# A change to a kernel

A Trainium2 kernel in Tile. Each change is traced through the code before it is run; then its result is given, and at the end why.

## The inputs

From the reference program:

~~~python
D_MODEL = 1024
BATCH = 1
SEQ = 256
DEPTH = 2
GRID_W = 64
CTX_LEN = 256
HEAD_DIM = 64
NA_HEADS = 4
WIN_H = 8
WIN_W = 16
GQA_Q_HEADS = 8
GQA_KV_HEADS = 2
GQA_GROUP = GQA_Q_HEADS // GQA_KV_HEADS
MLA_HEADS = 4
MLA_Q_RANK = 256
MLA_KV_RANK = 128
MLA_NOPE_DIM = 64
MLA_ROPE_DIM = 32
MLA_V_DIM = 64
ROPE_THETA = 10000.0
Q_BLOCK = 128
N_BRANCHES = 3
FFN_DIM = 2816
N_EXPERTS = 8
TOP_K = 2
EXPERT_DIM = 2816
EXPERT_ROW_BLOCK = 256
NORM_EPS = 1e-6
N_DENSE = (DEPTH + 1) // 2
N_MOE = DEPTH // 2
NA_WIDTH = NA_HEADS * HEAD_DIM
GQA_WIDTH = GQA_Q_HEADS * HEAD_DIM
MLA_WIDTH = MLA_HEADS * MLA_V_DIM
KV_SIZES = (NA_WIDTH, NA_WIDTH, GQA_KV_HEADS * HEAD_DIM, GQA_KV_HEADS * HEAD_DIM, MLA_KV_RANK, MLA_ROPE_DIM)
Q_SIZES = (NA_WIDTH, GQA_WIDTH, MLA_Q_RANK)
KV_WIDTH = sum(KV_SIZES)
Q_WIDTH = sum(Q_SIZES)
GATE_WIDTH = N_BRANCHES * D_MODEL
IN_WIDTH = KV_WIDTH + Q_WIDTH + GATE_WIDTH
NA_SCALE = HEAD_DIM ** -0.5
GQA_SCALE = HEAD_DIM ** -0.5
~~~

The reference program's inputs, by name, type and shape:

~~~text
x: float32 [1, 256, 1024]
c: float32 [1, 1024]
ctx: float32 [1, 256, 1024]
c_ctx: float32 [1024]
w_ada: float32 [2, 1024, 6144]
b_ada: float32 [2, 6144]
norm_mix: float32 [2, 1024]
norm_ffn: float32 [2, 1024]
w_in: float32 [2, 1024, 5024]
q_norm_gqa: float32 [2, 64]
k_norm_gqa: float32 [2, 64]
q_lora_norm: float32 [2, 256]
kv_lora_norm: float32 [2, 128]
w_uq: float32 [2, 256, 384]
w_ukv: float32 [2, 128, 512]
rpb: float32 [2, 4, 15, 31]
w_o_na: float32 [2, 256, 1024]
w_o_gqa: float32 [2, 512, 1024]
w_o_mla: float32 [2, 256, 1024]
w_out: float32 [2, 1024, 1024]
w_ffn_gu: float32 [1, 1024, 5632]
w_ffn_dn: float32 [1, 2816, 1024]
w_router: float32 [1, 1024, 8]
w_moe_gu: float32 [1, 8, 1024, 5632]
w_moe_dn: float32 [1, 8, 2816, 1024]
norm_final: float32 [1024]
~~~

## The kernel

This version passes the check below. Parts that the changes do not touch are left out, as marked.

~~~python
from contextlib import ExitStack, contextmanager
import numpy as np
import concourse.bass as bass
import concourse.tile as tile
from concourse import mybir
from concourse.bass import ds
FT = mybir.dt.float32
F16 = mybir.dt.float16
I32 = mybir.dt.int32
AF = mybir.ActivationFunctionType
OP = mybir.AluOpType
AX = mybir.AxisListType
PSUM = bass.MemoryType.PSUM
D = 1024
KD = 8
NTOK = 512
NLAT = 256
FF = 2816
NF = 22
NE = 8
CAP = 96
VW = 416
WS = 2.0 ** 10
AS = 2.0 ** 3
PSC = 2.0 ** 10
US = 1.0 / (WS * AS)
EPS = 1e-6
MASKED = -1e30
MAGIC = float(0x5F1FFFF9)
NEWTON, NEWTON_A = 0.703952253, 2.38924456
CST_W = {}
def _blocks(w):
    k, n = w.shape
    return w.reshape(k // 128, 128, n).transpose(1, 0, 2)
def _chunk_tile(w, col_lists):
    return np.concatenate([_blocks(w[:, c]).reshape(128, -1) for c in col_lists], axis=1)
def _perm():
    return [np.concatenate([np.arange(64) + 64 * c, np.arange(64) + 64 * (4 + c)]) for c in range(4)]
# ... lines 39 to 79 left out
ORDER_IN = ["ckv_kg", "kna", "qna", "v0", "v1", "cq", "qg0", "qg1", "g0_0", "g0_1", "g0_2", "g0_3", "up", "wo0"]
def tile_width(name):
    if name in ("v0", "v1"):
        return 4 * VW
    if name == "up":
        return 1536
    if name.startswith("gw"):
        return 1536 if name[2] == "1" else 1280
    if name.startswith("dn"):
        return 1408
    return 2048
def stream_names(i):
    n = list(ORDER_IN) + [f"gw{b}_{d}" for b in (1, 2) for d in range(8)]
    n += [f"wout{j}" for j in range(4)]
    if i == 0:
        n += [f"gu{f}" for f in range(NF)] + [f"dn{d}_{s}" for d in range(8) for s in range(2)]
    return n
def offsets(names):
    o, off = {}, 0
    for n in names:
        o[n] = off
        off += 128 * tile_width(n)
    return o, off
def rope_tables():
    rows = (np.arange(NLAT) // 64).astype(np.float32)
    cols = (np.arange(NLAT) % 64).astype(np.float32)
    def ang(half):
        n = half // 2
        inv = np.power(np.float32(10000.0), -np.arange(n, dtype=np.float32) / np.float32(n)).astype(np.float32)
        return np.concatenate([rows[:, None] * inv, cols[:, None] * inv], axis=-1).T.astype(np.float32)
    a = ang(32)
    cosg = np.tile(np.cos(a), (4, 1)).astype(np.float32)
    sing = np.tile(np.sin(a), (4, 1)).astype(np.float32)
# ... lines 113 to 121 left out
def const_mats():
# ... lines 123 to 132 left out
    tri = np.tile((np.arange(8)[None, :] < np.arange(8)[:, None]).astype(np.float32).reshape(1, 64), (128, 1))
    slot = np.tile(np.arange(128, dtype=np.float32)[None], (128, 1))
# ... lines 135 to 138 left out
CM = {}
# ... lines 140 to 143 left out
CM_W = _o
CV = {}
# ... lines 146 to 150 left out
CV_W = _o
def vectors(c, c_ctx, b_ada, norm_mix, norm_ffn, norm_final, q_norm, k_norm, q_lora, kv_lora):
    col = lambda v: v.reshape(-1, 128).T
    parts = [np.stack([col(c[0]), col(c_ctx)], axis=2).reshape(128, 16)]
    parts += [col(b_ada[0]), col(b_ada[1]), col(norm_mix[0]), col(norm_mix[1]), col(norm_ffn[0]), col(norm_ffn[1]),
              col(norm_final)]
    for v in (q_norm, k_norm):
        for i in range(2):
            parts.append(np.concatenate([v[i], v[i]])[:, None])
    parts += [col(q_lora[0]), col(q_lora[1]), col(kv_lora[0]), col(kv_lora[1])]
    return np.concatenate(parts, axis=1)
def na_bias(rpb):
    q = np.arange(NLAT)
    r, j = q // 64, q % 64
    col0 = np.clip(j - 8, 0, 48)
    dr = r[None, :] - r[:, None] + 7
    dc = np.clip(j[None, :] - j[:, None], -15, 15) + 15
    inside = (j[None, :] >= col0[:, None]) & (j[None, :] < col0[:, None] + 16)
    b = np.where(inside[None, None], rpb[:, :, dr, dc], np.float32(MASKED))
    return np.ascontiguousarray(b.reshape(2, 4, 2, 128, 256).transpose(3, 0, 2, 1, 4))
def moe_tiles(w_gu, w_dn, w_router):
    g = w_gu.reshape(NE, KD, 128, 2, NF, 128)
    g = g.transpose(0, 4, 2, 3, 1, 5).reshape(NE, NF, 128, 2048)
    d = w_dn.reshape(NE, 22, 128, 2, 512).transpose(0, 3, 1, 2, 4).reshape(NE, 11, 4, 128, 512)
    d = d.transpose(0, 1, 3, 2, 4).reshape(NE, 11, 128, 2048)
    return np.concatenate([g, d], axis=1).reshape(-1), np.ascontiguousarray(_blocks(w_router)).reshape(128, 64)
# ... lines 177 to 198 left out
def trunk(tc, A, out):
    nc = tc.nc
    V, S, T, G = nc.vector, nc.scalar, nc.tensor, nc.gpsimd
    cnt = [0]
    def nm(p="t"):
        cnt[0] += 1
        return f"{p}{cnt[0]}"
    def mul(o, a, b):
        V.tensor_tensor(o, a, b, op=OP.mult)
    def add(o, a, b):
        V.tensor_tensor(o, a, b, op=OP.add)
    def stt(o, a, s, b, op0=OP.mult, op1=OP.mult, **kw):
        return V.scalar_tensor_tensor(o, a, s, b, op0=op0, op1=op1, **kw)
    def split(hi, lo, src, scale):
        h = S.activation(hi, src, AF.Copy, scale=scale)
        return h, stt(lo, src, scale, hi, OP.mult, OP.subtract)
    p0 = tc.alloc_tile_pool(name="p0", bufs=1)
    st = tc.alloc_tile_pool(name="st", bufs=1)
    pp = tc.alloc_tile_pool(name="pp", bufs=1, space=PSUM)
    def psum(tag, bufs):
        return lambda shape=(128, 512), dt=FT: pp.tile(list(shape), dt, tag=tag, bufs=bufs, name=nm("p" + tag))
    pa, pg, pb = psum("a", 4), psum("g", 2), psum("b", 2)
    def dram(name, off, w):
        src = A[name]
        return bass.AP(tensor=src.tensor, offset=src.offset + off, ap=[[w, 128], [1, w]])
    RAW, WB = 4, 3
# ... lines 225 to 227 left out
    issued = [None]
    def take(kind, slots):
        order = [g for g in slots for _ in range(g[2])]
        g = order[turn[kind] % len(order)]
        turn[kind] += 1
        return g
    def new_raw():
        pool, tag, n = take("raw", raw_slots)
        return pool.tile([128, 2048], FT, tag=tag, bufs=n, name=nm("raw"))
    def load_raw(name, off, w=2048):
        raw = new_raw()
        nc.sync.dma_start(raw[:, :w], dram(name, off, w))
        return raw
    def load_w(name, off, w=2048):
        return split_w(load_raw(name, off, w), w)
    def new_parts():
        pool, tag, n = take("wb", wb_slots)
        return [pool.tile([128, 2048], F16, tag=tag + h, bufs=n, name=nm("w" + h)) for h in "hl"]
    @contextmanager
    def behind(*instructions):
        with ExitStack() as stack:
            for i in instructions:
                stack.enter_context(tc.issue_after(i.ins))
            yield
    def split_w(raw, w, parts=None, step=1024):
        if parts is None:
            parts = new_parts()
        hi, lo = parts
        for a in range(0, w, step):
            b = min(w, a + step)
            issued[0] = split(hi[:, a:b], lo[:, a:b], raw[:, a:b], WS)
        return hi, lo
    def prod(ps, sh, sl, mh, ml, first, last):
        T.matmul(ps, sh, mh, start=first, stop=False)
        T.matmul(ps, sh, ml, start=False, stop=False)
        T.matmul(ps, sl, mh, start=False, stop=last)
    def mm3(ps, terms):
        n = len(terms)
        for i, t in enumerate(terms):
            prod(ps, *t, i == 0, i == n - 1)
    vec = p0.tile([128, CV_W], FT, name="vec")
    nc.scalar.dma_start(vec, A["vec"])
    cmat = p0.tile([128, CM_W], FT, name="cmat")
    nc.scalar.dma_start(cmat, A["cmat"])
    xT = p0.tile([128, KD, NTOK], FT, name="xT")
    for k in range(0, KD, 2):
        nc.sync.dma_start(xT[:, k:k + 2, :].rearrange("p a b -> p (a b)"), A["xt"][:, k * 512:(k + 2) * 512])
    ropet = p0.tile([128, 7 * 128], FT, name="ropet")
    rope = ropet[:, :768].rearrange("p (a b) -> p a b", a=3)
    rope_n = ropet[:, 768:].rearrange("p (t c) -> p t c", t=2)
    def cv(n):
        o, w = CV[n]
        return vec[:, o:o + w]
    def cm(n):
        o, w = CM[n]
        return cmat[:, o:o + w]
# ... lines 284 to 286 left out
    ident16 = p0.tile([128, 128], F16, name="ident16")
    V.tensor_copy(ident16, ident)
    cs = p0.tile([128, 8, 2], FT, name="cs")
    cst = p0.tile([128, 16], FT, name="cst")
# ... lines 291 to 294 left out
    c32 = p0.tile([128, 8, 32], FT, name="c32")
    G.memset(c32, 0.0)
    V.tensor_copy(c32[:, :, 0:2], cs)
    mod = [p0.tile([128, 48, 2], FT, name=f"mod{i}") for i in range(2)]
    am = p0.tile([128, 2, 2, 8, 2], FT, name="am")
    sm = p0.tile([128, 2, 2, 8, 2], FT, name="sm")
    rs_n = p0.tile([128, 3, 4], FT, name="rs_n")
    bscale = p0.tile([128, 128], FT, name="bscale")
    V.tensor_scalar(bscale, ident, 8.0 * AS * AS, None, op0=OP.mult)
    def late_consts():
        nc.sync.dma_start(ropet, A["rope"])
    def ada_tile(pool, cb, t):
        raw = load_raw("ada1", t * 128 * 2048)
        for j in range(2):
            ch = 2 * t + j
            for s in range(2):
                if s == 1 and ch >= 16:
                    continue
                scr = pool.tile([128, D], F16, tag="scr", bufs=1, name=nm("scr"))
                stt(scr, raw[:, j * D:(j + 1) * D], 0.5, cb[:, s, :], OP.mult, OP.mult,
                    accum_out=mod[1][:, ch, s:s + 1])
# ... lines 316 to 322 left out
        half, what = divmod(g, 3)
# ... lines 324 to 332 left out
    def ada0_sums(c):
        ps = pg()
        for s in range(2):
            w = load_raw("ada0", (2 * c + s) * 128 * 2048)
            for k in range(4):
                T.matmul(ps[32 * k:32 * k + 32], c32[:, 4 * s + k, :], w[:, 512 * k:512 * k + 512],
                         start=(s == 0), stop=(s == 1))
        row = st.tile([128, 512], FT, tag="sq", bufs=3, name=nm("row"))
        S.copy(row, ps)
        return row
    def ada0_cols(row, ch):
        pm = pb([128, 4, 2])
        for k in range(4):
            T.matmul(pm[:, k], row[:, 128 * k:128 * k + 128], cm("pick"), start=True, stop=True)
        m = mod[0][:, ch:ch + 4, :]
        add(m, pm, cv("b0")[:, ch:ch + 4, None].to_broadcast([128, 4, 2]))
        return m
    def first_mod(half):
        d = slice(4 * half, 4 * half + 4)
        rows = [ada0_sums(2 * half + j) for j in range(2)]
        m = ada0_cols(rows[0], 8 + 4 * half)
        u = am[:, 0, 0, d]
        V.tensor_scalar(u, m, 1.0, AS, op0=OP.add, op1=OP.mult)
        mul(u, u, cv("nm0")[:, d, None].to_broadcast([128, 4, 2]))
        m = ada0_cols(rows[1], 4 * half)
        V.tensor_scalar(sm[:, 0, 0, d], m, AS, None, op0=OP.mult)
    def ada0_jobs():
        q = []
        for c in range(4, 12):
            q.append(lambda c=c: ada0_cols(ada0_sums(c), 4 * c))
            if c % 2:
                q.append(lambda g=c // 2: ada_group(0, g))
        return q
    def ada1_jobs(pool):
        cb = pool.tile([128, 2, D], FT, name="cb")
        cbf = cb.rearrange("p a b -> p (a b)")
        def prep():
            nc.sync.dma_start(cbf, bass.AP(tensor=A["cc"].tensor, offset=A["cc"].offset, ap=[[0, 128], [1, 2 * D]]))
            t = new_raw()
            S.activation(t, cbf, AF.Tanh, scale=0.5)
            stt(cbf, t, 1.0, cbf, OP.add, OP.mult)
# ... lines 374 to 379 left out
    def rsqrt(y, v, t):
        V.tensor_scalar(t.bitcast(I32), v.bitcast(I32), 1, None, op0=OP.logical_shift_right)
        V.tensor_scalar(y.bitcast(I32), t.bitcast(I32), -1.0, MAGIC, op0=OP.mult, op1=OP.add)
        mul(t, y, y)
        stt(t, t, -0.375 * NEWTON, v, OP.mult, OP.mult)
        stt(y, t, 0.375 * NEWTON * NEWTON_A, y, OP.add, OP.mult)
        mul(t, y, y)
        stt(v, t, 64.0 / 9.0, v, OP.mult, OP.mult)
        stt(t, v, -10.0 / 3.0, v, OP.add, OP.mult)
        stt(y, t, 5.0, y, OP.add, OP.mult)
    class Norm:
        def __init__(self, i, half, parts):
            self.i, self.half, self.parts = i, half, parts
            self.o = 128 * parts[0][0]
            self.n = 128 * (parts[-1][1] - parts[0][0])
            self.acc, self.lastsq, self.pr = {}, {}, {}
            self.late = 0
        def square(self, p, k):
            t0, t1 = self.parts[p]
            n = 128 * (t1 - t0)
            if k == 0:
                self.acc[p] = st.tile([128, n], FT, tag="acc", bufs=2, name=nm("acc"))
                S.activation(self.acc[p], xT[:, 0, 128 * t0:128 * t1], AF.Square)
                return
            sq = st.tile([128, 512], FT, tag="sq", bufs=3, name=nm("sq"))[:, :n]
            S.activation(sq, xT[:, k, 128 * t0:128 * t1], AF.Square)
            if self.late and k > self.late:
                self.partial(p, sq, False, k == KD - 1)
                return
            if k < KD - 1:
                add(self.acc[p], self.acc[p], sq)
            else:
                self.lastsq[p] = sq
            if self.late and k == self.late:
                self.ps = [pg([128, 1]), pa([128, 1])]
                self.partial(p, self.acc[p], True, False)
        def stats(self, p):
            self.sums(p)
            self.spread(p)
        def partial(self, p, x, first, last):
            t0, t1 = self.parts[p]
            for t in range(t0, t1):
                c = slice(128 * (t - t0), 128 * (t - t0) + 128)
                T.matmul(self.ps[t - t0], x[:, c], e_one, start=first, stop=last)
# ... lines 424 to 437 left out
        def spread(self, p):
            t0, t1 = self.parts[p]
            pr = pb()
            for t in range(t0, t1):
                T.transpose(pr[:, (t - t0) * 128:(t - t0 + 1) * 128], rs_n[:, 1, t:t + 1].to_broadcast([128, 128]), ident)
            self.pr[p] = pr[:, :128 * (t1 - t0)]
        def alloc(self):
            self.hh = st.tile([128, KD, self.n], F16, name=nm("hh"), tag="hh", bufs=1)
            self.hl = st.tile([128, KD, self.n], F16, name=nm("hl"), tag="hl", bufs=1)
        def apply(self, p, ks=range(KD)):
            t0, t1 = self.parts[p]
            i, half = self.i, self.half
            for k in ks:
                u = st.tile([128, 512], FT, tag="sq", bufs=3, name=nm("hu"))
                for s in range(2):
# ... lines 453 to 459 left out
                    stt(self.hl[:, k, h], uu, sm[:, i, half, k, s:s + 1], self.hh[:, k, h], OP.add, OP.subtract)
    def group(nrm, jobs, ks=range(KD)):
        for k in ks:
            for ps, w, j, c in jobs:
                o = j * 1024 + k * 128
                c = slice(c.start - nrm.o, c.stop - nrm.o)
                prod(ps, w[0][:, o:o + 128], w[1][:, o:o + 128], nrm.hh[:, k, c], nrm.hl[:, k, c],
                     k == 0, k == KD - 1)
    CTX, LAT, ALL = slice(0, 256), slice(256, 512), slice(0, NTOK)
    def token_slice(nrm, p):
        t0, t1 = nrm.parts[p]
        return slice(128 * t0, 128 * t1)
    def residual(ps, d, c, gate, o=0):
        for s in range(2):
            a, b = max(c.start, 256 * (1 - s)), min(c.stop, 256 * (2 - s))
            if a < b:
                stt(xT[:, d, a:b], ps[:, a - o:b - o], gate(s), xT[:, d, a:b], OP.mult, OP.add)
    def start(pool, nrm):
        raw_slots.append((pool, "raw2", 8))
        offs, _ = offsets(stream_names(0))
# ... lines 480 to 489 left out
        jobs = [(p4[0], wa, 0, ALL), (p4[1], wa, 1, ALL), (p4[2], wb, 0, ALL), (p4[3], wb, 1, ALL)]
# ... lines 491 to 496 left out
    def mixer(pool, i, ada_q, nrm, nxt, first=None):
        last = i == 1
# ... lines 499 to 501 left out
        offs, _ = offsets(stream_names(i))
        NF_ = 8 if last else 8
        def ada(n):
            for _ in range(n):
                if ada_q:
                    ada_q.pop(0)()
        def W(name, n=0):
            r = load_w(f"ws{i}", offs[name], tile_width(name))
            ada(n)
            return r
        def ft(name="f"):
            return pool.tile([128, NTOK], FT, tag="f", bufs=NF_, name=nm(name))
        def hl_tile(p, n, name, full=False):
            tag, b = ("h", 36) if not last else (("h", 13) if full else ("hq", 24))
            w = NTOK if full else nq
            return (pool.tile([p, w], F16, tag=tag, bufs=b, name=nm(name)),
                    pool.tile([p, w], F16, tag=tag, bufs=b, name=nm(name)))
        def proj(w, j, c):
            ps = pg()[:, :c.stop - c.start]
            group(nrm, [(ps, w, j, c)])
            return ps
        def up_proj(ps, w, offs_, mov):
            mm3(ps, [(w[0][:, o:o + 128], w[1][:, o:o + 128], m[0], m[1]) for o, m in zip(offs_, mov)])
        macc = pool.tile([128, KD, nq], FT, name=nm("macc"), tag="macc")
# ... lines 526 to 538 left out
        t_q = range(2 if last else 0, 4)
        def keep(ps, c):
            r, q = ft("rq"), ft("sqq")
            S.activation(q[:, c], ps, AF.Square, scale=US)
            V.tensor_scalar(r[:, c], ps, US, None, op0=OP.mult)
            return r, q
        def inv_rms(tiles, sets):
            t0, nt, n = tiles[0], len(tiles), sum(x[1] for x in sets)
            ps = pb([128, nt, n])
            sv = pool.tile([128, 3, nt, n], FT, tag="sv", bufs=3, name=nm("sv"))
# ... lines 549 to 559 left out
        def bcast(rstd, tiles, s, two):
            ps = pb()
            if two:
                xp = ft("xp").rearrange("p (t a b) -> p t a b", t=4, a=2)[:, :len(tiles)]
                S.copy(xp, rstd[:, :, s:s + 2][:, :, :, None].to_broadcast([128, len(tiles), 2, 64]))
            for j, t in enumerate(tiles):
                src = xp[:, j].rearrange("p a b -> p (a b)") if two else rstd[:, j, s:s + 1].to_broadcast([128, 128])
                T.transpose(ps[:, t * 128:(t + 1) * 128], src, ident)
            return ps
        def normed(r, c, ps_r, g):
            stt(r[:, c], r[:, c], g, ps_r[:, c])
        def turned(dst, r, c):
            pr = pg()
            T.matmul(pr[:, :256], cm("rot"), r[:, LAT], start=True, stop=True)
            t2 = ft("rt")[:, :NLAT]
            mul(t2, pr[:, :256], rope[:, 1, :])
            mul(r[:, LAT], r[:, LAT], rope[:, 0, :])
            add(r[:, LAT], r[:, LAT], t2)
            split(dst[0], dst[1], r[:, c], AS)
        def rope32(dst, ps, cl, clat):
            tmp = ft("rt")[:, :NLAT]
            stt(tmp[64:96], ps[96:128, clat], US, rope[96:128, 2, :])
            stt(dst[64:96, clat], ps[64:96, clat], US, rope[64:96, 2, :])
            add(dst[64:96, clat], dst[64:96, clat], tmp[64:96])
            if cl is not None:
                S.activation(dst[64:96, cl], ps[64:96, cl], AF.Copy, scale=US)
# ... lines 586 to 595 left out
        def qna_proj(j):
            if j == 0:
                qna.append(W("qna"))
            k_ = qn2[j]
            ps = proj(qna[0], j, qs)
            split(k_[0], k_[1], ps, AS * US)
            qna.append(k_)
# ... lines 603 to 607 left out
        def head_bias(h):
            b = pool.tile([128, NTOK], FT, tag="b", bufs=4, name=nm("bias")) if last else ft("bias")
            b = b.rearrange("p (t k) -> p t k", t=2)
            src = A["bias"]
            nc.sync.dma_start(b, bass.AP(tensor=src.tensor, offset=src.offset + i * 2048 + h * 256,
                                         ap=[[4096, 128], [1024, 2], [1, 256]]))
            return b
        def load_biases(c):
            for a in range(2):
                biases[2 * c + a] = head_bias(2 * c + a)
        vh = pool.tile([128, 4, 640], F16, name=nm("vh"), tag="vh")
        vl = pool.tile([128, 4, 640], F16, name=nm("vl"), tag="vl")
        krn = pool.tile([128, 4, 32], FT, name=nm("krn"), tag="krn")
        krp = pool.tile([128, 4, 96], FT, name=nm("krp"), tag="krp")
        G.memset(krp, 0.0)
        w0, w1 = W("v0"), W("v1")
        def value(t):
            ps = pa()[:, :VW]
            ts_ = slice(t * 128, t * 128 + 128)
            terms = []
            for k in range(KD):
                ww, o = (w0, VW * k) if k < 4 else (w1, VW * (k - 4))
                terms.append((nrm.hh[:, k, ts_], nrm.hl[:, k, ts_], ww[0][:, o:o + VW], ww[1][:, o:o + VW]))
            mm3(ps, terms)
            split(vh[:, t, :384], vl[:, t, :384], ps[:, :384], AS * US)
            S.activation(krn[:, t] if t >= 2 else krp[:, t, 64:], ps[:, 384:], AF.Copy, scale=US)
# ... lines 634 to 647 left out
        def gate0(d):
            if d % 2 == 0:
                gw[0] = W(f"g0_{d // 2}")
            S.activation(macc[:, d], proj(gw[0], d % 2, qs), AF.Tanh, scale=0.5 * US)
        cnq, qg, km, qm = [], [], [], []
        class Latent:
            def __init__(self):
                self.r, self.q = [], []
            def proj(self):
                if not self.r:
                    self.w = W("cq")
                r, q = keep(proj(self.w, len(self.r), qs), qs)
                self.r.append(r)
                self.q.append(q)
            def sums(self):
                self.rstd = inv_rms(t_q, [(self.q, 1, 256)])
            def spread(self):
                ps = bcast(self.rstd, t_q, 0, 0)
                for j, r in enumerate(self.r):
                    h = hl_tile(128, nq, "cn")
                    stt(r[:, qs], r[:, qs], cv(f"ql{i}")[:, j:j + 1], ps[:, qs])
                    split(h[0], h[1], r[:, qs], AS)
                    cnq.append(h)
        class Grouped:
            def __init__(self, g):
                self.g, self.r, self.q = g, [], []
            def proj(self):
                if not self.r:
                    self.w = W(f"qg{self.g}")
                r, q = keep(proj(self.w, len(self.r), qs), qs)
                self.r.append(r)
                self.q.append(q)
            def sums(self):
                self.rstd = inv_rms(t_q, [([q], 2, 64) for q in self.q])
            def spread(self):
                for j in range(2):
                    normed(self.r[j], qs, bcast(self.rstd, t_q, 2 * j, 1), cv(f"qn{i}"))
            def turn(self):
                for r in self.r:
                    k_ = hl_tile(128, nq, "qg")
                    turned(k_, r, qs)
                    qg.append(k_)
# ... lines 690 to 705 left out
        def mla_keys(hp):
            ps = pg()
            up_proj(ps, gw[1], [1024 + 128 * hp], [cn0])
            for a in range(2):
                split(km[2 * hp + a][0][0:64], km[2 * hp + a][1][0:64], ps[64 * a:64 * a + 64], AS * US)
        def mla_query(h):
            ps = pg()
            up_proj(ps[:, :nq], gw[1], [512 * k + 128 * h for k in range(2)], cnq)
            split(qm[h][0][0:64], qm[h][1][0:64], ps[0:64, :nq], AS * US)
            r32 = ft("r32")
            rope32(r32, ps, None if last else CTX, slice(nq - 256, nq))
            split(qm[h][0][64:96], qm[h][1][64:96], r32[64:96, :nq], AS)
        def mla_values():
            for t in range(4):
                ps = pg()[:, :256]
                ts_ = slice(t * 128, t * 128 + 128)
                mm3(ps, [(cn0[0][:, ts_], cn0[1][:, ts_], gw[1][0][:, 1280:1536], gw[1][1][:, 1280:1536])])
                split(vh[:, t, 384:], vl[:, t, 384:], ps, AS * US)
# ... lines 724 to 728 left out
        def more_pairs():
            for c in range(4):
                pairs.append([(qg[c], 64 * a, kg, 64 * a, 64, 256 + 64 * a, 0.125, None) for a in range(2)] + [qg[c]])
            for c in range(2):
                pairs.append([(qm[2 * c + a], 0, km[2 * c + a], 0, 96, 384 + 128 * c + 64 * a, 96.0 ** -0.5, None)
                              for a in range(2)] + [ym[c]])
        def weights(hd, ps, lat_group):
            nk = 512 if lat_group else 256
            sc = hd[6] / (AS * AS)
            sml = pool.tile([128, 8], FT, tag="sml", bufs=6, name=nm("sml"))
            mx, nb, sums, rc = (sml[:, 2 * j:2 * j + 2] for j in range(4))
            P = [ft("P") for _ in range(2 if lat_group else 1)]
            P = [p[:] for p in P] if lat_group else [P[0][:, :256], P[0][:, 256:]]
# ... lines 742 to 751 left out
            pt = pool.tile([128, 2, 8, 128], F16, tag="pt", bufs=3, name=nm("pt"))
            for t in range(2):
                pn = pool.tile([128, 2, nk], F16, tag="pn", bufs=3, name=nm("pn"))
# ... lines 755 to 789 left out
        def merge0(d):
            if d == 0:
                gw[2] = W("wo0")
            ps = pg()[:, :nq]
            up_proj(ps, gw[2], [256 * d, 256 * d + 128], [p[2] for p in pairs[:2]])
            stt(macc[:, d], macc[:, d], 1.0, ps, OP.add, OP.mult)
# ... lines 796 to 812 left out
        def weave(us, dense):
            n, done = len(us), 0
            for u in range(n + 1):
# ... lines 816 to 821 left out
                for j, f in enumerate(jobs):
                    if u and j == len(jobs) // 2:
                        values(*us[u - 1])
                    f()
                if u and not jobs:
                    values(*us[u - 1])
                done = upto
        f = lambda fn, *a: lambda: fn(*a)
        cq, g0, g1 = Latent(), Grouped(0), Grouped(1)
        prep = [[cq.proj, cq.proj],
# ... lines 832 to 834 left out
                [mla_prep, f(gate0, 2)]]
        if not last:
            load_biases(0)
        weave(units(0, 2), prep)
# ... lines 839 to 848 left out
        def out_proj(ps, w, a, c):
            c = slice(c.start - q0, c.stop - q0)
            up_proj(ps, w, [a * 1024 + k * 128 for k in range(KD)], [(mh[k][:, c], ml[k][:, c]) for k in range(KD)])
        halves = [token_slice(nxt, p) for p in range(len(nxt.parts))]
        def out_chunk(w, d, c):
            ps = (pa if d % 2 else pg)()[:, :c.stop - c.start]
            out_proj(ps, w, d % 2, c)
            residual(ps, d, c, lambda s: mod[i][:, 16 + d, s:s + 1], c.start)
            for p, h in enumerate(halves):
                if c in (qs, h):
                    nxt.square(p, d)
        for j in range(2):
            w = W(f"wout{j}")
            for a in range(2):
                out_chunk(w, 2 * j + a, qs)
        w = [W("wout2"), W("wout3")]
        if last:
            presplit.append(split_w(load_raw("wm", 0), 2048, step=2048))
        for p, c in enumerate(halves):
            for d in range(4, 8):
                out_chunk(w[d // 2 - 2], d, c)
                if last and p == 1 and d > 4:
                    (nxt.spread, lambda q: (nxt.alloc(), nxt.apply(q, range(4))), lambda q: None)[d - 5](0)
            if p == 0:
                (nxt.sums if last else nxt.stats)(0)
        while ada_q:
            ada_q.pop(0)()
    def ffn(pool, ada_q, nrm, nxt):
        offs, _ = offsets(stream_names(0))
        def W(name):
            r = load_w("ws0", offs[name], tile_width(name))
            if ada_q and name not in ("gu0", "gu1", "gu2"):
                ada_q.pop(0)()
            return r
        dh = pool.tile([128, NF, NTOK], F16, name="dh")
        dl = pool.tile([128, NF, NTOK], F16, name="dl")
        def act(f, p_g, p_u):
            t = pool.tile([128, NTOK], FT, tag="ft", bufs=2, name=nm("ft"))
            S.activation(t, p_g, AF.Silu, scale=US)
            mul(t, t, p_u)
            split(dh[:, f], dl[:, f], t, US * AS)
        nrm.alloc()
        w2 = [W("gu0"), W("gu1")]
        p4 = [pa() for _ in range(4)]
        for p in range(2):
# ... lines 894 to 897 left out
            group(nrm, [(p4[2 * f + a][:, c], w2[f], a, c) for f in range(2) for a in range(2)])
        act(0, p4[0], p4[1])
        act(1, p4[2], p4[3])
        for f in range(2, NF):
            w = W(f"gu{f}")
            p_g, p_u = pa(), pa()
            group(nrm, [(p_g, w, 0, ALL)])
            group(nrm, [(p_u, w, 1, ALL)])
            act(f, p_g, p_u)
        for d in range(8):
            ws = [W(f"dn{d}_{s}") for s in range(2)]
            if d == 7:
                while ada_q:
                    ada_q.pop(0)()
            for c in ([ALL] if d < 7 else [token_slice(nxt, p) for p in range(2)]):
                ps = pg()[:, :c.stop - c.start]
                mm3(ps, [(ws[f // 11][0][:, 128 * (f % 11):128 * (f % 11) + 128],
                          ws[f // 11][1][:, 128 * (f % 11):128 * (f % 11) + 128], dh[:, f, c], dl[:, f, c])
                         for f in range(NF)])
                residual(ps, d, c, lambda s: mod[0][:, 40 + d, s:s + 1], c.start)
                for p in range(2):
                    if c == ALL or c == token_slice(nxt, p):
                        nxt.square(p, d)
                if d == 7 and c == CTX:
                    nxt.stats(0)
    n_m0 = Norm(0, 0, [(0, 4)])
# ... lines 924 to 926 left out
    with tc.tile_pool(name="s0", bufs=1, reuse_waits="tile") as pool:
        p4_0 = start(pool, n_m0)
    with tc.tile_pool(name="m0", bufs=1, reuse_waits="tile") as pool:
        mixer(pool, 0, ada0_jobs(), n_m0, n_f0, p4_0)
    with tc.tile_pool(name="f0", bufs=1, reuse_waits="tile") as pool:
        ffn(pool, ada1_jobs(pool), n_f0, n_m1)
    px = tc.alloc_tile_pool(name="px", bufs=1, reuse_waits="tile")
    presplit = []
    wrf = px.tile([128, 64], FT, name="wrf")
    nc.scalar.dma_start(wrf, A["wr"])
    wrh = px.tile([128, 64], F16, name="wrh")
    wrl = px.tile([128, 64], F16, name="wrl")
    split(wrh, wrl, wrf, WS)
    lower = px.tile([128, 128], F16, name="lower")
    V.tensor_copy(lower, cm("lower"))
    ones16 = px.tile([128, 128], F16, name="ones16")
    V.memset(ones16, 1.0)
    with tc.tile_pool(name="m1", bufs=1, reuse_waits="tile") as pool:
        mixer(pool, 1, [], n_m1, n_f1)
    py_ = tc.alloc_tile_pool(name="py", bufs=1, reuse_waits="tile")
    hn = [py_.tile([128, 2, D], F16, name=f"hn{j}") for j in range(2)]
    posm = py_.tile([128, 2, NE], FT, name="posm")
    wsel = py_.tile([128, 2, NE, 2], F16, name="wsel")
    cnti = px.tile([128, 1], I32, name="cnti")
    slot = cm("slot")
    def route(pool):
        nrm = n_f1
        hh, hl = nrm.hh, nrm.hl
        pl = pg([128, 2, 8])
        def logits(t):
            ts_ = slice(128 * t, 128 * t + 128)
            mm3(pl[:, t, :], [(hh[:, k, ts_], hl[:, k, ts_], wrh[:, 8 * k:8 * k + 8], wrl[:, 8 * k:8 * k + 8])
                              for k in range(KD)])
            pts = [pa([128, D], F16) for _ in range(2)]
            for pt, src in zip(pts, (hh, hl)):
                for k in range(KD):
                    T.transpose(pt[:, 128 * k:128 * k + 128], src[:, k, ts_], ident16)
            return pts
# ... lines 965 to 968 left out
        nrm.apply(1)
        with behind(nrm.end):
            for j in range(2):
                c = S.copy(hn[j][:, 0, :], pts[j])
        pts = logits(1)
        with behind(c):
            c = S.copy(hn[1][:, 1, :], pts[1])
        V.tensor_copy(hn[0][:, 1, :], pts[0])
        L = pool.tile([128, 2, 8], FT, name="L")
        V.tensor_scalar(L, pl, US, None, op0=OP.mult)
        cmpt = pool.tile([128, 2, 8, 8], FT, name="cmpt")
        eqt = pool.tile([128, 2, 8, 8], FT, name="eqt")
        tri = cm("tri").rearrange("p (a b) -> p a b", a=8)
        sh = [128, 8, 8]
        for t in range(2):
            other, own = L[:, t, None, :].to_broadcast(sh), L[:, t, :, None].to_broadcast(sh)
            V.tensor_tensor(cmpt[:, t], other, own, op=OP.is_gt)
            V.tensor_tensor(eqt[:, t], other, own, op=OP.is_equal)
            mul(eqt[:, t], eqt[:, t], tri)
        add(cmpt, cmpt, eqt)
        rank = pool.tile([128, 2, 8], FT, name="rank")
        V.tensor_reduce(rank, cmpt, axis=AX.X, op=OP.add)
        sel = pool.tile([128, 2, 8], FT, name="sel")
        V.tensor_scalar(sel, rank, 1.5, None, op0=OP.is_lt)
        sel16 = pool.tile([128, 2, 8], F16, name="sel16")
        V.tensor_copy(sel16, sel)
        pq = pb([128, 3, 8])
        T.matmul(pq[:, 0], lower, sel16[:, 0], start=True, stop=True)
        T.matmul(pq[:, 1], ones16, sel16[:, 0], start=True, stop=False)
        T.matmul(pq[:, 1], lower, sel16[:, 1], start=False, stop=True)
        T.matmul(pq[:, 2], ones16, sel16[:, 0], start=True, stop=False)
        T.matmul(pq[:, 2], ones16, sel16[:, 1], start=False, stop=True)
        stt(posm, pq[:, 0:2], 1.0, sel, OP.add, OP.mult)
        V.tensor_scalar(posm, posm, -1.0, None, op0=OP.add)
        mxc = pool.tile([128, 1], FT, name="mxc")
        V.tensor_reduce(mxc, pq[:, 2], axis=AX.X, op=OP.max)
        V.tensor_copy(cnti, mxc)
        nm1 = pool.tile([128, 2], FT, name="nm1")
        V.tensor_reduce(nm1, L, axis=AX.X, op=OP.max)
        V.tensor_scalar(nm1, nm1, -1.0, None, op0=OP.mult)
        ex = pool.tile([128, 2, 8], FT, name="ex")
        with behind(c):
            for t in range(2):
                e_ = S.activation(ex[:, t], L[:, t], AF.Exp, bias=nm1[:, t:t + 1])
        with behind(e_):
            hi0 = S.activation(presplit[1][0], ahead[0], AF.Copy, scale=WS)
        mul(ex, ex, sel)
        sx = pool.tile([128, 2], FT, name="sx")
        V.tensor_reduce(sx, ex, axis=AX.X, op=OP.add)
# ... lines 1018 to 1020 left out
        V.tensor_copy(wsel[:, :, :, 0], ex)
        with behind(V.tensor_tensor(wsel[:, :, :, 1], ex, wsel[:, :, :, 0], op=OP.subtract)):
            issued[0] = hi0, stt(presplit[1][1], ahead[0], WS, presplit[1][0], OP.mult, OP.subtract)
        def rest(last):
            with behind(last, issued[0][1]):
                idle = pool.tile([128, 1], FT, name="idle")
                S.activation(idle, nm1[:, 0:1], AF.Silu)
                hi = S.activation(presplit[2][0], ahead[1], AF.Copy, scale=WS)
                issued[0] = hi, stt(presplit[2][1], ahead[1], WS, presplit[2][0], OP.mult, OP.subtract)
        return rest
    def slot_matrices(pool, es, pos, w, slots):
        n = len(es)
        P = pool.tile([128, 2, n, CAP], F16, tag=f"P{n}", bufs=1, name=nm("P"))
        for t in range(2):
            sh = [128, n, CAP]
            V.tensor_tensor(P[:, t], slots[:, None, :CAP].to_broadcast(sh), pos(t)[:, :, None].to_broadcast(sh),
                            op=OP.is_equal)
        PT = pool.tile([CAP, n, NLAT], F16, tag=f"PT{n}", bufs=1, name=nm("PT"))
        for a in range(0, n, 4):
            m = min(4, n - a)
            pt = pb([128, 4, NLAT], F16)
            for e in range(m):
                for t in range(2):
                    T.transpose(pt[:CAP, e, 128 * t:128 * t + 128], P[:, t, a + e], ident16)
            S.copy(PT[:, a:a + m], pt[:CAP, :m])
        pw = pb([128, n, 2])[:CAP]
        for e in range(n):
            for t in range(2):
                T.matmul(pw[:, e], P[:, t, e], w(t)[:, e, :], start=(t == 0), stop=(t == 1))
        wsl = pool.tile([CAP, n], FT, tag=f"wsl{n}", bufs=1, name=nm("wsl"))
        V.tensor_reduce(wsl, pw, axis=AX.X, op=OP.add)
        V.tensor_scalar(wsl, wsl, 1.0 / (WS * PSC), None, op0=OP.mult)
        return [(wsl[:, e:e + 1], PT[:, e], lambda t, e=e: P[:, t, e]) for e in range(n)]
    turned = [None]
    def gather(pool, P):
        xg = pool.tile([128, KD, 2, CAP], F16, tag="xg", bufs=2, name=nm("xg"))
        for j in range(2):
            for h in range(2):
                ps = (pb if h else pa)([128, 4, CAP])
                for k in range(4):
                    for t in range(2):
                        kk = 4 * h + k
                        T.matmul(ps[:, k], hn[j][:, t, 128 * kk:128 * kk + 128], P(t), start=(t == 0), stop=(t == 1))
                turned[0] = S.copy(xg[:, 4 * h:4 * h + 4, j], ps)
        return xg
    def expert(pool, wsl, xg, tile_of, jobs, meanwhile, last=lambda *y: None, halves=(lambda *y: None,) * 2):
        n_hl = NF
        hdh = pool.tile([128, n_hl, CAP], F16, tag="hd", bufs=2, name=nm("hdh"))
        hdl = pool.tile([128, n_hl, CAP], F16, tag="hd", bufs=2, name=nm("hdl"))
        later = [last]
        def catch_up(keep=0):
            while len(later) > keep:
                with behind(*issued[0]):
                    later.pop(0)()
        for b in range(11):
            n, q = (4, b % 2) if b < 10 else (2, 0)
            if q == 0:
                ps = [pa([128, n, CAP]) for _ in range(2)]
            for j in range(2):
                w = tile_of(2 * b + j)
                for a in range(2):
                    for k in range(KD):
                        c = slice(1024 * a + 128 * k, 1024 * a + 128 * k + 128)
                        prod(ps[a][:, 2 * q + j], w[0][:, c], w[1][:, c], xg[:, k, 0], xg[:, k, 1], k == 0, k == KD - 1)
            if b:
                catch_up()
            if q or b == 10:
                t_ = pool.tile([128, 4, CAP], FT, tag="ht", bufs=2, name=nm("ht"))[:, :n]
                f = slice(2 * (b - q), 2 * (b - q) + n)
                S.activation(t_, ps[0], AF.Silu, scale=US)
                mul(t_, t_, ps[1])
                later.append(lambda f=f, t_=t_: split(hdh[:, f], hdl[:, f], t_, US * AS))
            if jobs and b > 1:
                jobs.pop(0)()
        while jobs:
            jobs.pop(0)()
        yh = pool.tile([CAP, D], F16, tag="yh", bufs=4, name=nm("yh"))
        yl = pool.tile([CAP, D], F16, tag="yl", bufs=4, name=nm("yl"))
        res = None
        def half(n, py):
            split(yh[:, 512 * n:512 * n + 512], yl[:, 512 * n:512 * n + 512], py, wsl)
            halves[n](yh, yl)
        for j in range(44):
            n, f = divmod(j, NF)
            begin, end = j % NF == 0, j % NF == NF - 1
            if j % 4 == 0:
                w = tile_of(22 + j // 4)
            if j == 4:
                catch_up()
            if j == 12:
                res = meanwhile()
            if j == 32:
                catch_up()
            if begin:
                py = pg()[:CAP]
            c = slice(512 * (j % 4), 512 * (j % 4) + 512)
            T.matmul(py, hdh[:, f], w[0][:, c], start=begin, stop=False)
            T.matmul(py, hdh[:, f], w[1][:, c], start=False, stop=False)
            T.matmul(py, hdl[:, f], w[0][:, c], start=False, stop=end)
            if end:
                later.append(lambda n=n, py=py: half(n, py))
        return yh, yl, res, catch_up
    def combine(ys, nrm=None):
        def job(d):
            ps = pb()[:, :NLAT]
            n = 2 * len(ys)
            j = 0
            for yh, yl, PT in ys:
                for y in (yh, yl):
                    T.matmul(ps, y[:, 128 * d:128 * d + 128], PT, start=(j == 0), stop=(j == n - 1))
                    j += 1
            stt(xT[:, d, LAT], ps, g2s[:, d:d + 1], xT[:, d, LAT], OP.mult, OP.add)
            if nrm is not None:
                nrm.square(0, d)
        return [lambda d=d: job(d) for d in range(KD)]
    def finish(nrm):
        ot = new_raw().rearrange("p (k t) -> p k t", k=KD)
        for k in range(KD):
            S.activation(ot[:, k], xT[:, k, LAT], AF.Copy, scale=cv("nfin")[:, k:k + 1])
        nrm.stats(0)
        rows = out.rearrange("(k p) t -> p k t", p=128)
        for h in range(4):
            ks = slice(2 * h, 2 * h + 2)
            mul(ot[:, ks], ot[:, ks], nrm.pr[0][:, None, :].to_broadcast([128, 2, NLAT]))
            (nc.scalar if h % 2 else nc.sync).dma_start(rows[:, ks], ot[:, ks])
    g2s = px.tile([128, 8], FT, name="g2s")
    V.tensor_scalar(g2s, mod[1][:, 40:48, 0], WS, None, op0=OP.mult)
    with (tc.tile_pool(name="mo", bufs=1, reuse_waits="tile") as pool,
          tc.tile_pool(name="mr", bufs=1, reuse_waits="tile") as mr):
        raw_slots.append((mr, "raw2", 6))
        ahead = [load_raw("wm", t * 128 * 2048) for t in range(1, 4)]
        presplit.extend(new_parts() for _ in range(2))
        rest = route(pool)
        raw_slots.extend([(st, "hh", 1), (st, "hl", 1)])
        ys = []
        def moe_w(e, t):
            if e == 0 and t < len(presplit):
                return presplit[t]
            if e == 0 and t <= len(ahead):
                return split_w(ahead[t - 1], 2048, step=2048)
            return split_w(load_raw("wm", (33 * e + t) * 128 * 2048), 2048, step=2048)
        def matrices(a, b):
            return slot_matrices(pool, range(a, b), lambda t: posm[:, t, a:b], lambda t: wsel[:, t, a:b], slot)
        jobs, ys, late = [], [], lambda: None
        with behind(issued[0][0]):
            slots = matrices(0, 1)
            xg = gather(pool, slots[0][2])
        rest(turned[0])
        def other_slots():
            with behind(*issued[0]):
                slots.extend(matrices(1, NE))
        jobs = [other_slots]
        for e in range(NE):
            wsl, PT = slots[e][:2]
            if e == NE - 1:
                nrm = Norm(1, 0, [(2, 4)])
                nrm.late = 3
                expert(pool, wsl, xg, lambda t: moe_w(e, t), jobs, lambda: None, late,
                       [lambda yh, yl, n=n: [job() for job in combine([(yh, yl, PT)], nrm)[4 * n:4 * n + 4]]
                        for n in range(2)])[3]()
                break
            def next_slots():
                with behind(*issued[0]):
                    return gather(pool, slots[e + 1][2])
            yh, yl, xg, late = expert(pool, wsl, xg, lambda t: moe_w(e, t), jobs, next_slots, late)
            ys.append((yh, yl, PT))
            if e in (2, NE - 2):
                jobs, ys = combine(ys), []
        finish(nrm)
        del raw_slots[1:]
    most = nc.values_load(cnti[0:1, 0:1], min_val=0, max_val=NLAT)
    with tc.If(most > CAP):
        with tc.tile_pool(name="mo2", bufs=1) as pool, tc.tile_pool(name="dr", bufs=1,
                                                                    space=bass.MemoryType.DRAM) as dp:
            dpos = dp.tile([NE, 128, 2], FT, name="dpos")
            dsel = dp.tile([NE, 128, 4], F16, name="dsel")
# ... lines 1197 to 1200 left out
            for first_slot in range(CAP, NLAT, CAP):
                slot2 = pool.tile([128, 128], FT, tag="slot2", name=nm("slot2"))
                V.tensor_scalar(slot2, slot, float(first_slot), None, op0=OP.add)
                with tc.For_i(0, NE, 1) as e:
                    pe = pool.tile([128, 2], FT, tag="pe", name=nm("pe"))
                    we = pool.tile([128, 2, 2], F16, tag="we", name=nm("we"))
                    nc.sync.dma_start(pe, dpos[ds(e, 1)].rearrange("o p t -> (o p) t"))
                    nc.sync.dma_start(we.rearrange("p a b -> p (a b)"), dsel[ds(e, 1)].rearrange("o p t -> (o p) t"))
                    def tile_of(t):
                        raw = new_raw()
                        nc.sync.dma_start(raw, wm[ds(e, 1), t].rearrange("o p n -> (o p) n"))
                        return split_w(raw, 2048)
                    (wsl, PT, P), = slot_matrices(pool, range(1), lambda t: pe[:, t:t + 1], lambda t: we[:, t:t + 1],
                                                  slot2)
                    xg = gather(pool, P)
                    yh, yl, _, late = expert(pool, wsl, xg, tile_of, [], lambda: None)
                    late()
                    for job in combine([(yh, yl, PT)]):
                        job()
            nrm = Norm(1, 0, [(2, 4)])
            for k in range(KD):
                nrm.square(0, k)
            finish(nrm)
    return _close(tc, (py_, px, pp, st, p0))
def _close(tc, pools):
    for p in pools:
        p.release()
def kernel(**inputs):
    import concourse.bacc as bacc
    from concourse.bass_utils import run_bass_kernel_spmd
    arrays = host_arrays(**{k: np.asarray(v) for k, v in inputs.items()})
    nc = bacc.Bacc("TRN2", target_bir_lowering=False, num_devices=1)
    A = {k: nc.dram_tensor(f"in_{k}", v.shape, mybir.dt.from_np(v.dtype), kind="ExternalInput").ap()
         for k, v in arrays.items()}
    out = nc.dram_tensor("out_t", (D, NLAT), FT, kind="ExternalOutput").ap()
    with tile.TileContext(nc) as tc:
        trunk(tc, A, out)
    r = run_bass_kernel_spmd(nc, [{f"in_{k}": v for k, v in arrays.items()}], core_ids=[0])
    return np.ascontiguousarray(r.results[0]["out_t"].T)[None]
~~~

## The check

Each version is built for the chip and then run in the instruction-level simulator with its race detector on. The run must end, and the outputs must be finite and agree with the reference within bounds. A version can fail by a data race, a semaphore race, a deadlock, NaN or inf, wrong values, a read of memory that it has not written, or a refusal by the build. The simulator fills memory that was never written with NaN and refuses most reads of bytes that still belong to an earlier tile. Tile gives a tile its slot at its first write; tiles of one tag take their slots in the order in which the code first writes them, while other ready work may be reordered; a deadlock over slots is found when the kernel is built. The race detector takes semaphore waits and drains, with what follows from them, as order. Queue order serves between TensorE's matmuls and transposes, except in the row-tile case below; on another engine it does not order a compute instruction's write after an earlier compute instruction's read, whatever the distance. It also counts as data races, when nothing orders them, two engines on one PSUM bank and 32-partition quadrant, reads included; two matmuls from different row tiles of one tiling mode into one bank and quadrant; and two Pool instructions in which different Q7 cores both read or both write the same 16 partitions, the cores being counted from each operand's start partition. A wait on an engine's compute instruction covers its earlier compute instructions. Most reads of SBUF or PSUM bytes last written under another tensor's name are refused, padding included.

## Change 1, to the kernel above

~~~diff
--- before.py
+++ after.py
@@ -1051,8 +1051,19 @@
         V.tensor_reduce(wsl, pw, axis=AX.X, op=OP.add)
         V.tensor_scalar(wsl, wsl, 1.0 / (WS * PSC), None, op0=OP.mult)
         return [(wsl[:, e:e + 1], PT[:, e], lambda t, e=e: P[:, t, e]) for e in range(n)]
-    turned = [None]
-    def gather(pool, P):
+    turned, due, tick = [None], [], [0]
+    def put_off(n, job):
+        due.append((tick[0] + n, job))
+    def step(all_=False):
+        tick[0] += 1
+        while due and (all_ or due[0][0] <= tick[0]):
+            job = due.pop(0)[1]
+            if all_:
+                job()
+            else:
+                with behind(*issued[0]):
+                    job()
+    def gather(pool, P, n=0):
         xg = pool.tile([128, KD, 2, CAP], F16, tag="xg", bufs=2, name=nm("xg"))
         for j in range(2):
             for h in range(2):
@@ -1061,35 +1072,36 @@
                     for t in range(2):
                         kk = 4 * h + k
                         T.matmul(ps[:, k], hn[j][:, t, 128 * kk:128 * kk + 128], P(t), start=(t == 0), stop=(t == 1))
-                turned[0] = S.copy(xg[:, 4 * h:4 * h + 4, j], ps)
+                if n:
+                    put_off(n, lambda h=h, j=j, ps=ps: S.copy(xg[:, 4 * h:4 * h + 4, j], ps))
+                else:
+                    turned[0] = S.copy(xg[:, 4 * h:4 * h + 4, j], ps)
         return xg
-    def expert(pool, wsl, xg, tile_of, jobs, meanwhile, last=lambda *y: None, halves=(lambda *y: None,) * 2):
+    def expert(pool, wsl, xg, tile_of, jobs, meanwhile, halves=(lambda *y: None,) * 2):
         n_hl = NF
         hdh = pool.tile([128, n_hl, CAP], F16, tag="hd", bufs=2, name=nm("hdh"))
         hdl = pool.tile([128, n_hl, CAP], F16, tag="hd", bufs=2, name=nm("hdl"))
-        later = [last]
-        def catch_up(keep=0):
-            while len(later) > keep:
-                with behind(*issued[0]):
-                    later.pop(0)()
+        def tile(t):
+            w = tile_of(t)
+            step()
+            return w
+        def act(ps, f):
+            t_ = pool.tile([128, 4, CAP], FT, tag="ht", bufs=2, name=nm("ht"))[:, :f.stop - f.start]
+            S.activation(t_, ps[0], AF.Silu, scale=US)
+            mul(t_, t_, ps[1])
+            put_off(1, lambda: split(hdh[:, f], hdl[:, f], t_, US * AS))
         for b in range(11):
             n, q = (4, b % 2) if b < 10 else (2, 0)
             if q == 0:
                 ps = [pa([128, n, CAP]) for _ in range(2)]
             for j in range(2):
-                w = tile_of(2 * b + j)
+                w = tile(2 * b + j)
                 for a in range(2):
                     for k in range(KD):
                         c = slice(1024 * a + 128 * k, 1024 * a + 128 * k + 128)
                         prod(ps[a][:, 2 * q + j], w[0][:, c], w[1][:, c], xg[:, k, 0], xg[:, k, 1], k == 0, k == KD - 1)
-            if b:
-                catch_up()
             if q or b == 10:
-                t_ = pool.tile([128, 4, CAP], FT, tag="ht", bufs=2, name=nm("ht"))[:, :n]
-                f = slice(2 * (b - q), 2 * (b - q) + n)
-                S.activation(t_, ps[0], AF.Silu, scale=US)
-                mul(t_, t_, ps[1])
-                later.append(lambda f=f, t_=t_: split(hdh[:, f], hdl[:, f], t_, US * AS))
+                put_off(2, lambda ps=ps, f=slice(2 * (b - q), 2 * (b - q) + n): act(ps, f))
             if jobs and b > 1:
                 jobs.pop(0)()
         while jobs:
@@ -1104,13 +1116,9 @@
             n, f = divmod(j, NF)
             begin, end = j % NF == 0, j % NF == NF - 1
             if j % 4 == 0:
-                w = tile_of(22 + j // 4)
-            if j == 4:
-                catch_up()
+                w = tile(22 + j // 4)
             if j == 12:
                 res = meanwhile()
-            if j == 32:
-                catch_up()
             if begin:
                 py = pg()[:CAP]
             c = slice(512 * (j % 4), 512 * (j % 4) + 512)
@@ -1118,8 +1126,8 @@
             T.matmul(py, hdh[:, f], w[1][:, c], start=False, stop=False)
             T.matmul(py, hdl[:, f], w[0][:, c], start=False, stop=end)
             if end:
-                later.append(lambda n=n, py=py: half(n, py))
-        return yh, yl, res, catch_up
+                put_off(2, lambda n=n, py=py: half(n, py))
+        return yh, yl, res
     def combine(ys, nrm=None):
         def job(d):
             ps = pb()[:, :NLAT]
@@ -1129,9 +1137,14 @@
                 for y in (yh, yl):
                     T.matmul(ps, y[:, 128 * d:128 * d + 128], PT, start=(j == 0), stop=(j == n - 1))
                     j += 1
-            stt(xT[:, d, LAT], ps, g2s[:, d:d + 1], xT[:, d, LAT], OP.mult, OP.add)
-            if nrm is not None:
-                nrm.square(0, d)
+            def update():
+                stt(xT[:, d, LAT], ps, g2s[:, d:d + 1], xT[:, d, LAT], OP.mult, OP.add)
+                if nrm is not None:
+                    nrm.square(0, d)
+            if nrm is None:
+                put_off(2, update)
+            else:
+                update()
         return [lambda d=d: job(d) for d in range(KD)]
     def finish(nrm):
         ot = new_raw().rearrange("p (k t) -> p k t", k=KD)
@@ -1161,7 +1174,7 @@
             return split_w(load_raw("wm", (33 * e + t) * 128 * 2048), 2048, step=2048)
         def matrices(a, b):
             return slot_matrices(pool, range(a, b), lambda t: posm[:, t, a:b], lambda t: wsel[:, t, a:b], slot)
-        jobs, ys, late = [], [], lambda: None
+        ys = []
         with behind(issued[0][0]):
             slots = matrices(0, 1)
             xg = gather(pool, slots[0][2])
@@ -1175,17 +1188,17 @@
             if e == NE - 1:
                 nrm = Norm(1, 0, [(2, 4)])
                 nrm.late = 3
-                expert(pool, wsl, xg, lambda t: moe_w(e, t), jobs, lambda: None, late,
+                expert(pool, wsl, xg, lambda t: moe_w(e, t), jobs, lambda: None,
                        [lambda yh, yl, n=n: [job() for job in combine([(yh, yl, PT)], nrm)[4 * n:4 * n + 4]]
-                        for n in range(2)])[3]()
+                        for n in range(2)])
                 break
             def next_slots():
-                with behind(*issued[0]):
-                    return gather(pool, slots[e + 1][2])
-            yh, yl, xg, late = expert(pool, wsl, xg, lambda t: moe_w(e, t), jobs, next_slots, late)
+                return gather(pool, slots[e + 1][2], 2)
+            yh, yl, xg = expert(pool, wsl, xg, lambda t: moe_w(e, t), jobs, next_slots)
             ys.append((yh, yl, PT))
             if e in (2, NE - 2):
                 jobs, ys = combine(ys), []
+        step(True)
         finish(nrm)
         del raw_slots[1:]
     most = nc.values_load(cnti[0:1, 0:1], min_val=0, max_val=NLAT)
@@ -1213,10 +1226,11 @@
                     (wsl, PT, P), = slot_matrices(pool, range(1), lambda t: pe[:, t:t + 1], lambda t: we[:, t:t + 1],
                                                   slot2)
                     xg = gather(pool, P)
-                    yh, yl, _, late = expert(pool, wsl, xg, tile_of, [], lambda: None)
-                    late()
+                    yh, yl, _ = expert(pool, wsl, xg, tile_of, [], lambda: None)
+                    step(True)
                     for job in combine([(yh, yl, PT)]):
                         job()
+                        step(True)
             nrm = Norm(1, 0, [(2, 4)])
             for k in range(KD):
                 nrm.square(0, k)
~~~

### Trace

**Step 1. Hunks.**
- H1: adds `due`, `tick`, `put_off`, `step`; `gather` gains `n`.
- H2a: with `n`, the four copies from PSUM (tags a, b) into `xg` are put off.
- H2b: `expert` drops `later`/`catch_up`; every `tile(t)` calls `step()`; `act` (tag ht, reads two tag-a tiles) is put off 2, its `split` into `hdh`/`hdl` (tag hd) a further 1.
- H3: the down loop loses `catch_up` at j = 4 and 32.
- H4: `half` (tag g to `yh`/`yl`) is put off 2.
- H5: the `xT` update of `combine` (tag b) is put off 2 when `nrm is None`.
- H6, H7: `late` is removed; `next_slots` calls `gather(..., 2)` without `behind`; `step(True)` precedes `finish`.
- H8: `step(True)` calls in the overflow branch.

**Step 2. The clock.** One expert makes 33 `tile` calls. Relative to its start, tile index t runs its `step` at tick t+1, before that tile's matmuls are traced. A job put off n at tick s runs at the first step with tick ≥ s+n, provided the head of `due` is ripe. Dependencies come from access history in trace order, so a read traced before a write does not wait for that write.

**Step 3. The full groups (H2b).**
- b = 1 ends at tick 4. `act` for f 0..3 is due 6 (tile 5), its split due 7.
- Likewise the acts run at 10, 14, 18, 22 and the splits at 11, 15, 19, 23, covering f 0..19.

The first down tile is index 22, tick 23. The split of f 16..19 runs in that step, ahead of `T.matmul(py, hdh[:, f], ...)` for j = 0. Chunks 0..19 are in place on time.

**Step 4. The last group, b = 10.**
- Tiles 20 and 21 are ticks 21 and 22, so `put_off(2, ...)` gives due 24 for f = `slice(20, 22)`.
- Down tile j/4 has tick 23 + j/4. Tick 24 is j = 4, where `act` runs; its split is due 25, j = 8.
- The first read of `hdh[:, 20]` is at j = 20, tick 28.

Can an unripe head block the split? After tick 22 the queue holds at most split (23), act (24), and split (25) once act has run. Combine updates put off at ticks 6, 8, …, 20 are due by 22. The due ticks stay non-decreasing, so every chunk is written three ticks before its first read.

**Step 5. Tag a, four slots.** Gate groups allocate pairs at ticks 0, 4, 8, 12, 16, 20. The pair of group g+2 needs group g's slots. It is first written after tick 4g+9, while act g was traced at tick 4g+6, and that act needs only group g's matmuls. The b = 10 pair, written at tick 21, reuses slots freed by the act at 18. No cycle arises here.

In `gather(..., 2)` at j = 12 (tick 26), two tag-a tiles are taken, and all earlier acts were traced by tick 24. Each `ps[:, k]` group runs start then stop before the next begins, as in the earlier code.

**Step 6. Tag b, two slots (H2a, H5).**
- `gather` takes two tag-b tiles (h = 1, j = 0 and 1), exactly the two slots. Both are written at tick 26 and read by copies due 28. No third tag-b tile is written in between.
- Combine job d runs after b = d+2, at tick 2d+6, and its update is due 2d+8. That step precedes job d+1's allocation, so at most two tiles are live. Eight jobs fit b = 2..9, and none is left for `while jobs`.
- `other_slots` at tick 6 of e = 0 uses tag b with immediate readers.

The `xg` copies (tick 28) precede the next expert's first read (tick 34). With bufs=2, the new `xg` takes the slot of the expert before the current one, which was released long ago.

**Step 7. `half` (H4).**
- j = 21 is tick 28, so `half(0)` is due 30 (j = 28).
- j = 43 is tick 33, so `half(1)` is due 35, the second tile of the next expert.

Tag g has two slots. The next `py` is first written 23 ticks into the next expert, after both halves are traced.

Do the combine reads follow the writes? For e = 2, `yh[:, 512:]` is written at tick 2 of expert 3, and job 0 runs at tick 6. The same holds for e = 6. The allocation pattern on tag yh is unchanged: ys of e = 0..2 hold three of four slots until tick 20 of expert 3, and expert 3's `yh` takes the fourth. Those of e = 3..6 hold four, released by the jobs at ticks 6..20 of expert 7, before its `half(0)` at tick 30. The lambda binds `n` and `py`, and `wsl`, `yh`, `yl` belong to each call's own scope.

**Step 8. The last expert.** Updates from e = 3..6 are all traced by tick 22. `half(0)` at tick 30 runs jobs d = 0..3 with immediate `update()`. At k = 3 `square` takes `pg([128, 1])` and `pa([128, 1])`. Tag g then holds `py1` plus this tile, since `py0` was read by `half(0)`'s split. That is two slots, and the release of `py0` needs only matmuls j ≤ 21. `half(1)` is left in `due`, and `step(True)` runs it before `finish`, so d = 4..7 are updated and squared before `ot` reads `xT`.

**Step 9. The `behind(*issued[0])` edges.** Each put-off job that the `step()` of a `tile` call runs now queues behind the latest weight split on ScalarE and VectorE. Could that split need something the job releases? The split of tile t needs a weight slot freed by the matmuls of an earlier tile, with `WB` = 3 (the slot lists sit in lines left out). Those matmuls need PSUM slots, `hdh` chunks or `xg` produced by jobs traced at earlier steps.

Example: act 0 sits behind split 5, which waits on the matmuls of tile 2. Those need only group 0's slots. Every job also follows its split in trace order, so the edges point backwards, and each slot wait of steps 5 to 8 is on a release traced earlier. Tag hd closes too: the next `hdh` is first written at tick 7, after all down matmuls of the previous expert. Tag ht closes as well: each `t_` is split one tick after its act.

For e = 0, tiles 0..2 are presplit, and `issued[0]` is the pair set in `rest`. No job is due before tick 6.

**Step 10. PSUM banks.** The Trainium skill, PSUM — Partial Sum Buffer, states that two engines on one bank and quadrant collide. `act` reads `ps[0]` on ScalarE and `ps[1]` on VectorE, which are separate tiles and banks. `split` of `py` reads on both engines, but the `stt` also reads `hi`, so it waits on the ScalarE write. Each deferred reader follows all matmuls into its tile in trace order. The removed `behind` in `next_slots` carried queue order only, not data waits.

**Step 11. Overflow branch (H8).** `due` is empty on entry because of the earlier `step(True)`. Inside the loop body, `step(True)` traces `half(1)` before `combine`, and each job's update is flushed at once. Nothing put off crosses the loop boundary. The local name `tile` shadows the module only inside `expert`.

**Step 12. Forecast.** No new tags, shapes or operands appear, so space is unchanged. The riskiest access is the read of `hdh[:, 20]` and `hdl[:, 20]` at j = 20, closed by `put_off(1, lambda: split(hdh[:, f], ...))` firing at tick 25 against 28. Next is the tag-b pair held across two ticks, which fits its two slots exactly. A slot deadlock under scheduling is the residual risk, but the printed lines show no cycle. The version is expected to pass.

Verdict before the run: it passes the check (chance of passing: 85 in 100).

### Result

The version passed the check. It also gave the right result on a Trainium2 chip.

## Why change 1 passed

A near version deadlocked:

~~~text
DeadlockException: Deadlock detected!
Tile pb2720_23790 (needed by I-23791, InstMatmult from kernel.py::1138) is waiting for a slot of tag 'b' of pool 'pp' (bufs=2); all of that tag's slots are held by pb2718_23784, pb2719_23787.
If the tiles on a line above must be live at the same time, raise bufs= for their tag or give some of them another tag.
  line 1249, in kernel: with tile.TileContext(nc) as tc:
~~~

From that version to this one:

~~~diff
--- before.py
+++ after.py
@@ -1231,4 +1231,5 @@
                     for job in combine([(yh, yl, PT)]):
                         job()
+                        step(True)
             nrm = Norm(1, 0, [(2, 4)])
             for k in range(KD):
~~~

The weakest place was the deferred update in `combine`. With `nrm is None`, each job writes a fresh `ps = pb()[:, :NLAT]` and leaves its reader, the `stt` into `xT`, to `put_off(2, update)`. The code and the message give tag b two slots (`psum("b", 2)`), and a slot stays held until its tile's last use, here the put-off reader, has run.

In the main path the two `tile` calls of each b tick the clock. Job d runs at tick 2d+6 and its update is traced at 2d+8, just before job d+1.

The overflow loop `for job in combine([(yh, yl, PT)])` has no `tile` call between jobs. Only the `step(True)` after `job()` traces each update there. Without it, eight tiles are written in the first `first_slot` pass and their readers are traced only after that `For_i` body, in the next pass, so the third tile finds no slot.

The message fits: pb2720 waits on pb2718 and pb2719. The names are consecutive and the ids are three apart, which likely means one tile and two matmuls per job. It does not say which `first_slot` pass. The original kernel was protected by the `stt` standing directly after the matmuls.

Slot deadlocks are found at build time, whatever `most > CAP` gives. No run shows whether that branch executed, so its values count as not run.

The trace in hindsight. Step 4's "every chunk is written three ticks before its first read" gives only the least margin: it holds for f 20 and 21 (25 against 28), while f 16..19 has four (23 against 27) and earlier chunks have more.

Steps 3, 4, 6 and 7 decided the main path, and their ticks recount correctly. Step 11 named the deciding line ("each job's update is flushed at once") but did not count eight jobs against two tag-b slots. Step 12 ranked the `hdh[:, 20]` read first and omitted this place.

Step 9 rested on the weight slot lists in left-out lines, as it said. Step 8's use of tag g leaves out `sums`, which is unprinted.

The successful build settles the residual doubt about a slot deadlock.

To carry over. When a tile's reader is deferred through a tick-driven queue, check every call site of the producer, including branches where nothing ticks, and count the tiles written before the first flush against the tag's `bufs`.
